# A change to a kernel

A Trainium2 kernel in Tile. Each change is traced through the code before it is run; then its result is given, and at the end why.

## The inputs

From the reference program:

~~~python
D_MODEL = 2048
BATCH = 1
SEQ = 512
DEPTH = 1
DEC_BATCH = 1
DEC_SEQ = 256
PAST_LEN = 128
MIX_WIDTH = D_MODEL
ATTN_HEAD_DIM = 128
ATTN_WIDTH = MIX_WIDTH // 2
ATTN_HEADS = ATTN_WIDTH // ATTN_HEAD_DIM
DILATED_PATTERNS = ((128, 1), (512, 4), (2048, 16))
ATTN_BLOCK = 64
DN_KEY_DIM = 128
DN_VAL_DIM = 128
DN_VAL_WIDTH = MIX_WIDTH - ATTN_WIDTH
DN_HEADS = DN_VAL_WIDTH // DN_VAL_DIM
DN_KEY_WIDTH = DN_HEADS * DN_KEY_DIM
DN_CONV_CH = 2 * DN_KEY_WIDTH + DN_VAL_WIDTH
CONV_WIDTH = 5
CHUNK = 64
N_DIR = 2
PROJ_SIZES = (ATTN_WIDTH, ATTN_WIDTH, ATTN_WIDTH, ATTN_WIDTH,
              DN_KEY_WIDTH, DN_KEY_WIDTH, DN_VAL_WIDTH, DN_VAL_WIDTH,
              N_DIR * DN_HEADS, N_DIR * DN_HEADS)
PROJ_WIDTH = sum(PROJ_SIZES)
NORM_EPS = 1e-6
NEG_BIG = -1e30
kernel_name = 'hybrid_dilated_attn_gated_deltanet_encoder'
_drawn_inputs = setup_inputs
def setup_inputs(seed: int = 0) -> dict:
    key = jax.random.key(seed)
    ks = jax.random.split(key, 11)
    f32 = jnp.float32
    x_prompt = jax.random.normal(ks[0], (BATCH, SEQ, D_MODEL), f32)
    x_sample = jax.random.normal(ks[1], (DEC_BATCH, DEC_SEQ, D_MODEL), f32)
    norm_in_gain = 1.0 + 0.02 * jax.random.normal(ks[2], (DEPTH, D_MODEL), f32)
    w_in = jax.random.normal(ks[3], (DEPTH, D_MODEL, PROJ_WIDTH), f32) * (D_MODEL ** -0.5)
    conv_w = jax.random.normal(ks[4], (DEPTH, CONV_WIDTH, DN_CONV_CH), f32) * (CONV_WIDTH ** -0.5)
    a_log = jnp.log(jax.random.uniform(ks[5], (DEPTH, N_DIR, DN_HEADS), f32, minval=1.0, maxval=16.0))
    dt = jnp.exp(jax.random.uniform(ks[6], (DEPTH, N_DIR, DN_HEADS), f32,
                                    minval=float(np.log(1e-3)), maxval=float(np.log(1e-1))))
    dt_bias = dt + jnp.log(-jnp.expm1(-dt))
    delta_norm_gain = 1.0 + 0.02 * jax.random.normal(ks[7], (DEPTH, DN_VAL_DIM), f32)
    w_out = jax.random.normal(ks[8], (DEPTH, MIX_WIDTH, D_MODEL), f32) * (MIX_WIDTH ** -0.5)
    final_norm_gain = 1.0 + 0.02 * jax.random.normal(ks[9], (D_MODEL,), f32)
    return {'x_prompt': x_prompt, 'x_sample': x_sample, 'norm_in_gain': norm_in_gain, 'w_in': w_in,
            'conv_w': conv_w, 'a_log': a_log, 'dt_bias': dt_bias, 'delta_norm_gain': delta_norm_gain,
            'w_out': w_out, 'final_norm_gain': final_norm_gain}
def setup_inputs(seed=0):
    import zlib
    import numpy as np
    out = dict(_drawn_inputs(seed))
    spreads = {}
    factors = {'norm_in_gain': 4.217, 'delta_norm_gain': 6.963, 'final_norm_gain': 2.786}
    for name, (base, spread) in spreads.items():
        noise = np.random.default_rng([zlib.crc32(name.encode()), seed]).standard_normal(out[name].shape)
        drawn = base * np.exp(spread * noise) if base else spread * noise
        out[name] = jnp.asarray(drawn.astype(out[name].dtype))
    for name, factor in factors.items():
        out[name] = (out[name] * factor).astype(out[name].dtype)
    return out
~~~

## The kernel

This version passes the check below. Parts that the changes do not touch are left out, as marked.

~~~python
import numpy as np
import concourse.bass as bass
import concourse.tile as tile
from concourse import mybir
F32 = mybir.dt.float32
F32R = mybir.dt.float32r
AF = mybir.ActivationFunctionType
ALU = mybir.AluOpType
AX = mybir.AxisListType
PSUM = bass.MemoryType.PSUM
WPRI = 1500
WBUF = (2, 4)
SUB = lambda nc: nc.vector
P = 128
D = 2048
NK = 16
T = 768
TP, TS = 512, 256
NT = T // P
HALF = T // 2
NH = 8
EPS = 1e-6
DK_SCALE = 128.0 ** -0.5
C_ID, C_GT, C_LT, C_LE, C_GE, C_ONE, C_NF, C_NB = [i * P for i in range(8)]
def constants():
    m = np.arange(P)[:, None]
    i = np.arange(P)[None, :]
    f = np.float32
    neg = f(-1e30)
    return np.concatenate([
        (m == i), (m > i), (m < i), (m <= i), (m >= i), np.ones((P, P)),
        np.where(i < m, neg, 0), np.where(i > m, neg, 0),
    ], axis=1).astype(f)
def bias_tables():
    delta = np.arange(896)[None, :] - 384 - np.arange(P)[:, None]
    a = np.abs(delta)
    cnt = sum(((a % d == 0) & (a <= 64 * d)).astype(np.int64) for d in (1, 4, 16))
    lncnt = np.where(cnt > 0, np.log(np.maximum(cnt, 1)), -1e30)
    return np.stack([lncnt - 2.0 ** -(h + 1) * a for h in range(NH)]).astype(np.float32)
MARK=[]
def MK(label,i):
    MARK.append((label,getattr(i,"name",None) or i.ins.name))
    return i
def encoder_kernel(tc, xT, wt, wab, wo, convw, gain, dngain, fgain, alog, dtb, cst, tabs, yT, dbg=None):
    nc = tc.nc
    V, A, G, PE, SY = nc.vector, nc.scalar, nc.gpsimd, nc.tensor, nc.sync
    dbg = dbg or {}
    mixD = tc.dram_tile([NK, P, T], F32, name="mixD")
    with (
        tc.tile_pool(name="cp", bufs=1) as cp,
        tc.tile_pool(name="xp", bufs=1) as xp,
        tc.tile_pool(name="wp", bufs=1) as wp,
        tc.tile_pool(name="pm", bufs=4, space=PSUM) as pm,
        tc.tile_pool(name="pd", bufs=4, space=PSUM) as pd,
    ):
        def side_ps(name):
            return pd.tile([P, 512], F32, tag="sd", name=name)
        def const(c, n, name, dt=F32):
            t = cp.tile([P, n], F32, name=name)
            SY.dma_start(t, cst[:, c:c + n])
            return t
        g_in = cp.tile([P, NK], F32, name="g_in")
        SY.dma_start(g_in, gain)
        def wsplit(src, name):
            with tc.high_priority(offset=WPRI):
                ws = wp.tile([P, 512], F32, tag="wst", name="st" + name, bufs=WBUF[0])
                SY.dma_start(ws, src)
                r = []
                for j in (0, 1):
                    c = slice(256 * j, 256 * j + 256)
                    hi = wp.tile([P, 256], F32R, tag="whi", name=f"hi{name}{j}", bufs=WBUF[1])
                    A.copy(hi, ws[:, c])
                    lo = wp.tile([P, 256], F32R, tag="wlo", name=f"lo{name}{j}", bufs=WBUF[1])
                    V.tensor_tensor(out=lo, in0=ws[:, c], in1=hi.bitcast(F32), op=ALU.subtract)
                    r.append((hi, lo))
            return r
        xh, xl = [None] * NK, [None] * NK
        def xtiles(k, what):
            xh[k] = xp.tile([P, T], F32R, tag=f"xh{k}", name=f"xh_{what}{k}")
            xl[k] = xp.tile([P, T], F32R, tag=f"xl{k}", name=f"xl_{what}{k}")
        def kstep(ps, hi, lo, c0, m, k, first, last):
            for h in (0, 1):
                PE.matmul(ps[h][:m, :HALF], hi[:, c0:c0 + m], xh[k][:, h * HALF:(h + 1) * HALF], start=first, stop=False)
            for h in (0, 1):
                PE.matmul(ps[h][:m, :HALF], hi[:, c0:c0 + m], xl[k][:, h * HALF:(h + 1) * HALF], start=False, stop=False)
            for h in (0, 1):
                PE.matmul(ps[h][:m, :HALF], lo[:, c0:c0 + m], xh[k][:, h * HALF:(h + 1) * HALF], start=False, stop=last)
        def acc_pair(name):
            return [pm.tile([P, 512], F32, tag="mm", name=f"mm{name}_{h}") for h in (0, 1)]
        rB = cp.tile([P, T], F32, name="rB")
        eps_t = cp.tile([P, 1], F32, name="eps_t")
        V.memset(eps_t, EPS)
        def rms_rows(acc, out, ones):
            for h in (0, 1):
                s = slice(h * HALF, (h + 1) * HALF)
                pr = side_ps(f"rms{h}")
                PE.matmul(pr[:, :HALF], ones, acc[:, s], start=True, stop=True)
                A.activation(out[:, s], pr[:, :HALF], AF.Ln, bias=eps_t, scale=1.0 / D)
            A.activation(out, out, AF.Exp, scale=-0.5)
        with tc.tile_pool(name="sp", bufs=1) as sp:
            KB = 256
            TAGS = dict(f768=(3 * KB, 2), kq=(6 * KB, 2), AT=(6 * KB, 1), intra=(6 * KB, 2), XT=(6 * KB, 1), DN=(896, 1),
                        PB=(4 * KB, 1), PBT=(4 * KB, 1), dec=(2 * KB, 1), ktok=(3 * KB, 2), vtok=(3 * KB, 2),
                        oacc=(3 * KB, 1), cacc=(T + 4, 1), tmp=(256, 1), T3=(384, 1))
            def st(tag, shape, name, dt=F32):
                n, bufs = TAGS[tag]
                t = sp.tile([P, n], dt, tag=tag, name=name, bufs=bufs)
                w = int(np.prod(shape))
                v = t[:, :w]
                if len(shape) == 2:
                    v = v.rearrange("p (a b) -> p a b", a=shape[0])
                elif len(shape) == 3:
                    v = v.rearrange("p (a b c) -> p a b c", a=shape[0], b=shape[1])
                return v
            def f768(name):
                return st("f768", (T,), name)
            ps_k0 = acc_pair("k0")
            ps_ab = [side_ps("ab0"), side_ps("ab1")]
            xacc = f768("xacc")
            spots = ("AT", "intra", "XT", "kq", "kq", "oacc", "ktok", "vtok")
            hab = None
            for k in range(NK):
                xst = st(spots[k % 8], (T,), f"xst{k}")
                SY.dma_start(xst, xT[k])
                if k == 0:
                    wst = st("dec", (512,), "wab")
                    SY.dma_start(wst, wab)
                    hab = [st("PB", (512,), "habh", F32R), st("PBT", (512,), "habl", F32R)]
                    A.copy(hab[0], wst)
                    V.tensor_tensor(out=hab[1], in0=wst, in1=hab[0].bitcast(F32), op=ALU.subtract)
                if k % 4 == 0:
                    hk = wsplit(wt[40][:, k * P:(k + 4) * P], f"k0_{k}")
                xtiles(k, "x")
                A.mul(xh[k], xst, g_in[:, k:k + 1])
                V.scalar_tensor_tensor(out=xl[k], in0=xst, scalar=g_in[:, k:k + 1], in1=xh[k].bitcast(F32),
                                       op0=ALU.mult, op1=ALU.subtract)
                if k == 0:
# ... lines 138 to 141 left out
                kstep(ps_k0, *hk[k % 4 // 2], (k % 2) * P, P, k, k == 0, k == NK - 1)
                kstep(ps_ab, *hab, k * 32, 32, k, k == 0, k == NK - 1)
            ident = const(C_ID, P, "ident")
            mgl = st("oacc", (2, P), "mgl")
# ... lines 146 to 150 left out
            cw = cp.tile([P, 24, 5], F32, name="cw")
            SY.dma_start(cw, convw)
            dng = cp.tile([P, 1], F32, name="dng")
            SY.dma_start(dng, dngain)
            L_r, id_r = [], None
            for nm, m in (("gt", m_gt), ("lt", m_lt)):
                t = cp.tile([P, P], F32R, name="r_" + nm)
                A.copy(t, m)
                L_r.append(t)
            id_r = cp.tile([P, P], F32R, name="id_r")
            A.copy(id_r, ident)
            negm = cp.tile([P, 2, P], F32R, name="negm")
# ... lines 163 to 167 left out
            SH = [P, 2, NT, NH]
            def gt(name, dt=F32, shape=SH):
                return cp.tile(shape, dt, name=name)
            scr = st("AT", (6, 2 * NT * NH), "scr")
            def gtmp(j):
                return scr[:, j].rearrange("p (d t h) -> p d t h", d=2, t=NT)
            abs_ = f768("abs_")
            for h in (0, 1):
                s = slice(h * HALF, (h + 1) * HALF)
                V.tensor_tensor(out=abs_[:32, s], in0=ps_ab[h][:32, :HALF], in1=rB[:32, s], op=ALU.mult)
            pg = side_ps("pg")
            for t in range(NT):
                PE.transpose(pg[:, t * 32:(t + 1) * 32], abs_[:32, t * P:(t + 1) * P], ident[:32, :32])
# ... lines 181 to 189 left out
            db16 = cp.tile([P, 2, NH], F32, name="db16")
            SY.dma_start(db16.rearrange("p d h -> p (d h)"), dtb.partition_broadcast(P))
            al16 = cp.tile([P, 2, NH], F32, name="al16")
# ... lines 193 to 214 left out
            V.tensor_tensor(out=glo, in0=gg, in1=ghi.bitcast(F32), op=ALU.subtract)
            pg2 = side_ps("pg2")
            nd = NT * NH
            for d in (0, 1):
# ... lines 219 to 225 left out
            expo = cp.tile([P, 2 * NT], F32, name="expo")
# ... lines 227 to 232 left out
            for i in (0,):
                c = cp.tile([P, T + 8], F32, name=f"cin{i}")
                V.memset(c[:, 0:2], 0.0)
                V.memset(c[:, 514:518], 0.0)
                V.memset(c[:, 774:776], 0.0)
                cins.append(c)
            def project(f, post):
                ps = acc_pair(f"f{f}")
                for q in range(4):
                    hl = wsplit(wt[f][:, q * 512:(q + 1) * 512], f"f{f}_{q}")
                    for kk in range(4):
                        k = q * 4 + kk
                        kstep(ps, *hl[kk // 2], (kk % 2) * P, P, k, k == 0, k == NK - 1)
                    if q == 3:
                        post(ps)
                    yield
            n_cin = [0]
            def conv_silu(ps, ctile, dst_p, dst_s):
# ... lines 251 to 263 left out
            def normed(ps, dst, scale=None):
                for h in (0, 1):
                    s = slice(h * HALF, (h + 1) * HALF)
                    if scale is None:
                        V.tensor_tensor(out=dst[:, s], in0=ps[h][:, :HALF], in1=rB[:, s], op=ALU.mult)
                    else:
                        V.scalar_tensor_tensor(out=dst[:, s], in0=ps[h][:, :HALF], scalar=scale, in1=rB[:, s],
                                               op0=ALU.mult, op1=ALU.mult)
            gates = {}
            def gate_post(key):
                def post(ps):
                    g = f768("gate" + key)
                    normed(ps, g)
                    A.activation(g, g, AF.Silu)
                    gates[key] = g
                return post
            tiles6 = ((0, 4), (4, 6))
            def delta_phase():
                dp = sp
                PB = st("PB", (32, 32), "PB")
                PBT = st("PBT", (32, 32), "PBT")
                G.memset(PB, 0.0)
                G.memset(PBT, 0.0)
                XT = st("XT", (2, NT, P), "XT")
                G.memset(XT, 0.0)
                DN = st("DN", (2, NT, 64), "DN")
                G.memset(DN, 0.0)
                DA = [tc.dram_tile([2, 4, NT, 32, 32], F32, name=f"DA{i}") for i in (0, 1)]
                DX = [tc.dram_tile([2, 4, NT, 32, 32], F32, name=f"DX{i}") for i in (0, 1)]
                DD = [tc.dram_tile([2, 4, NT, 32, 32], F32, name=f"DD{i}") for i in (0, 1)]
                kqs, vts = {}, {}
                def q_post(h, slot):
                    def post(ps):
                        if h not in kqs:
                            kqs[h] = st("kq", (NT, 2, P), f"kq{h}")
                        kq = kqs[h]
                        conv_silu(ps, (8 + h) if slot == 0 else h, kq[:, 0:4, slot, :], kq[:, 4:6, slot, :])
                    return post
                def v_post(h):
                    def post(ps):
                        v = f768(f"vT{h}")
                        vts[h] = v
                        v3 = v.rearrange("p (t i) -> p t i", i=P)
                        conv_silu(ps, 16 + h, v3[:, 0:4], v3[:, 4:6])
                    return post
                def side(h):
                    kq, vT = kqs[h], vts[h]
                    ktok = st("ktok", (NT, P), f"ktok{h}")
                    vtok = st("vtok", (NT, P), f"vtok{h}")
                    ss = dp.tile([P, 2 * NT], F32, tag="ss", name=f"ss{h}", bufs=2)
                    for slot in (0, 1):
                        for t0, t1 in tiles6:
                            n = t1 - t0
                            pk = side_ps(f"tr{h}_{slot}{t0}")
                            for t in range(t0, t1):
                                MK(("trk",h),PE.transpose(pk[:, (t - t0) * P:(t - t0 + 1) * P], kq[:, t, slot, :], ident))
                            if slot == 0:
                                A.copy(ktok[:, t0:t1].rearrange("p t i -> p (t i)"), pk[:, :n * P])
                            for t in range(t0, t1):
                                jk = sp.tile([P, P], F32, tag="junk", name=f"jk{h}_{slot}{t}", bufs=1)
                                A.activation(jk, pk[:, (t - t0) * P:(t - t0 + 1) * P], AF.Square,
                                             accum_out=ss[:, slot * NT + t:slot * NT + t + 1])
                            yield
                    V.tensor_scalar(out=ss, in0=ss, scalar1=EPS, scalar2=None, op0=ALU.add)
                    pw = dp.tile([P, 2 * NT], F32, tag="pw", name=f"pw{h}", bufs=2)
                    G.tensor_tensor(out=pw, in0=ss, in1=expo, op=ALU.pow)
                    rk2 = dp.tile([P, NT], F32, tag="rk2", name=f"rk2{h}", bufs=2)
                    V.reciprocal(rk2, ss[:, :NT])
                    rho = dp.tile([P, 2, NT], F32, tag="rho", name=f"rho{h}", bufs=2)
                    nrho = dp.tile([P, 2, NT], F32, tag="nrho", name=f"nrho{h}", bufs=2)
                    rhoe = dp.tile([P, 2, NT], F32, tag="rhoe", name=f"rhoe{h}", bufs=2)
                    V.tensor_tensor(out=rho, in0=beta[:, :, :, h], in1=rk2.unsqueeze(1).to_broadcast([P, 2, NT]), op=ALU.mult)
                    V.tensor_scalar(out=nrho, in0=rho, scalar1=-1.0, scalar2=None, op0=ALU.mult)
                    V.tensor_tensor(out=rhoe, in0=rho, in1=eglm[:, :, :, h], op=ALU.mult)
                    for t0, t1 in tiles6:
                        n = t1 - t0
                        pk = side_ps(f"trv{h}_{t0}")
                        for t in range(t0, t1):
                            PE.transpose(pk[:, (t - t0) * P:(t - t0 + 1) * P], vT[:, t * P:(t + 1) * P], ident)
                        V.tensor_tensor(out=vtok[:, t0:t1], in0=pk[:, :n * P].rearrange("p (t i) -> p t i", i=P),
                                        in1=pw[:, t0:t1].unsqueeze(2).to_broadcast([P, n, P]), op=ALU.mult)
                        yield
                    AT = st("AT", (2, NT, P), f"AT{h}")
                    intra = st("intra", (2, NT, P), f"in{h}")
                    for t0 in range(0, NT, 2):
                        rhl = []
                        for d in (0, 1):
                            rh = dp.tile([P, 2, P], F32R, tag="rh", name=f"rh{h}_{t0}{d}", bufs=1)
                            rl = dp.tile([P, 2, P], F32R, tag="rl", name=f"rl{h}_{t0}{d}", bufs=1)
                            rhl.append((rh, rl))
                            for tt in (0, 1):
                                for dst, gv in ((rh, ghi), (rl, glo)):
                                    G.tensor_scalar(out=dst[:, tt], in0=m_in[d],
                                                    scalar1=gv.bitcast(F32)[:, d, t0 + tt, h:h + 1], scalar2=1.0,
                                                    op0=ALU.mult, op1=ALU.mult)
                        pdc = side_ps(f"dc{h}_{t0}")
                        for d in (0, 1):
                            s = slice(2 * d * P, 2 * (d + 1) * P)
# ... lines 362 to 365 left out
                        A.activation(dec.rearrange("p d t i -> p (d t i)"), pdc, AF.Exp)
                        pq = side_ps(f"kk{h}_{t0}").rearrange("p (t s i) -> p t s i", t=2, s=2)
                        for tt in (0, 1):
                            MK(("kk",h),PE.matmul(pq[:, tt], kq[:, t0 + tt, 0, :], kq[:, t0 + tt], start=True, stop=True))
                        for d in (0, 1):
                            for tt in (0, 1):
# ... lines 372 to 374 left out
                        for d in (0, 1):
                            V.tensor_tensor(out=intra[:, d, t0:t0 + 2], in0=pq[:, :, 1], in1=dec[:, d], op=ALU.mult)
                        yield
                    da, dx, dd = DA[h % 2], DX[h % 2], DD[h % 2]
                    for b in range(4):
# ... lines 380 to 384 left out
                    E = SUB(nc)
# ... lines 386 to 399 left out
                    for d in (0, 1):
                        for b in range(4):
                            r = slice(32 * b, 32 * b + 32)
                            SY.dma_start(XT[r, d, :, r], dx[d, b].rearrange("t j i -> j t i"))
                            if b in ((0, 1, 2), (1, 2, 3))[d]:
                                c = 32 * (b % 2)
                                SY.dma_start(DN[r, d, :, c:c + 32], dd[d, b].rearrange("t j i -> j t i"))
                    yield
                    p1 = side_ps(f"m1_{h}")
                    p1v = p1[:, :NT * 32].rearrange("p (t i) -> p t i", i=32)
                    B = lambda n: slice(32 * n, 32 * n + 32)
# ... lines 411 to 416 left out
                    A.copy(T1, p1v)
                    yield
                    py = side_ps(f"m2_{h}")
                    pyt = py[:, :NT * 32].rearrange("p (t i) -> p t i", i=32)
                    pyn = side_ps(f"m2n_{h}")[:, :NT * 32].rearrange("p (t i) -> p t i", i=32)
                    for t in range(NT):
                        for g in (0, 1):
                            lo_, hi_ = B(2 * g), B(2 * g + 1)
                            PE.matmul(pyt[lo_, t], T1[hi_, t], XT[hi_, 0, t, hi_], start=True, stop=True)
                            PE.matmul(pyt[hi_, t], T1[lo_, t], XT[lo_, 1, t, lo_], start=True, stop=True)
                        PE.matmul(pyn[B(1), t], XT[B(1), 0, t, B(1)], T1[B(1), t], start=True, stop=True)
                        PE.matmul(pyn[B(2), t], XT[B(2), 1, t, B(2)], T1[B(2), t], start=True, stop=True)
                    A.copy(DN[B(1), 0, :, 0:32], pyn[B(1)])
                    A.copy(DN[B(2), 1, :, 32:64], pyn[B(2)])
                    for g in (0, 1):
                        lo_, hi_ = B(2 * g), B(2 * g + 1)
                        V.tensor_copy(XT[lo_, 0, :, hi_], pyt[lo_])
                        V.tensor_copy(XT[hi_, 1, :, lo_], pyt[hi_])
                    yield
                    p3 = side_ps(f"m3_{h}")[:, :NT * 64].rearrange("p (t i) -> p t i", i=64)
                    U, W = slice(0, 64), slice(64, 128)
                    for t in range(NT):
                        PE.matmul(p3[W, t], AT[U, 0, t, W], DN[U, 0, t], start=True, stop=True)
                        PE.matmul(p3[U, t], AT[W, 1, t, U], DN[W, 1, t], start=True, stop=True)
                    T3 = st("T3", (NT, 64), f"T3_{h}")
                    A.copy(T3, p3)
                    yield
                    p4 = side_ps(f"m4_{h}")[:, :NT * 64].rearrange("p (t i) -> p t i", i=64)
                    for t in range(NT):
                        MK(("m4",h),PE.matmul(p4[U, t], T3[W, t], XT[W, 0, t, W], start=True, stop=True))
                        PE.matmul(p4[W, t], T3[U, t], XT[U, 1, t, U], start=True, stop=True)
                    V.tensor_copy(XT[U, 0, :, W], p4[U])
                    V.tensor_copy(XT[W, 1, :, U], p4[W])
                    yield
                    if h == 0 and "XT" in dbg:
                        SY.dma_start(dbg["XT"], XT)
                        SY.dma_start(dbg["AT"], AT)
                        SY.dma_start(dbg["intra"], intra)
                        SY.dma_start(dbg["kq"], kq)
                    oacc = st("oacc", (NT, P), f"oa{h}")
                    seen = set()
                    chains = [dict(d=d, ts=ts if d == 0 else ts[::-1], S=None, c=ci)
                              for ci, (ts, d) in enumerate(((list(range(4)), 0), (list(range(4)), 1), ([4, 5], 0), ([4, 5], 1)))]
                    for s in range(4):
                        live = [c for c in chains if s < len(c["ts"])]
                        for c in live:
                            d, t = c["d"], c["ts"][s]
                            c["nm"] = f"{h}_{d}_{t}"
                            if s == 0:
                                c["R"] = vtok[:, t]
                                continue
                            pk = side_ps("ks" + c["nm"])
                            c["pk"] = pk
                            PE.matmul(pk[:, :P], kq[:, t, 0, :], c["S"], start=True, stop=True)
                            PE.matmul(pk[:, P:2 * P], kq[:, t, 1, :], c["S"], start=True, stop=True)
                            R = dp.tile([P, P], F32, tag="R", name="R" + c["nm"], bufs=2)
                            V.scalar_tensor_tensor(out=R, in0=pk[:, :P], scalar=negegc[:, d, t, h:h + 1], in1=vtok[:, t],
                                                   op0=ALU.mult, op1=ALU.add)
                            c["R"] = R
                            sc = egc[:, d, t, h:h + 1]
                            if t in seen:
                                V.scalar_tensor_tensor(out=oacc[:, t], in0=pk[:, P:2 * P], scalar=sc, in1=oacc[:, t],
                                                       op0=ALU.mult, op1=ALU.add)
                            else:
                                A.mul(oacc[:, t], pk[:, P:2 * P], sc)
                                seen.add(t)
                            yield
                        for c in live:
                            d, t = c["d"], c["ts"][s]
                            pY = side_ps("Y" + c["nm"])
                            MK(("Y",h),PE.matmul(pY[:, :P], XT[:, d, t], c["R"], start=True, stop=True))
                            z = dp.tile([P, P], F32, tag="z", name="z" + c["nm"], bufs=2)
                            A.mul(z, pY[:, :P], rho[:, d, t:t + 1])
                            c["z"] = z
                            if s < len(c["ts"]) - 1:
                                z2 = dp.tile([P, P], F32, tag="z2", name="z2" + c["nm"], bufs=2)
                                V.tensor_scalar(out=z2, in0=pY[:, :P], scalar1=rhoe[:, d, t:t + 1], scalar2=None, op0=ALU.mult)
                                c["z2"] = z2
                            yield
                            pO = side_ps("O" + c["nm"])
                            if s < len(c["ts"]) - 1:
                                PE.matmul(pO[:, P:2 * P], ktok[:, t], c["z2"], start=True, stop=True)
                            PE.matmul(pO[:, :P], intra[:, d, t], z, start=True, stop=True)
                            if s < len(c["ts"]) - 1:
                                if s == 0:
                                    Sn = dp.tile([P, P], F32, tag=f"S{c['c']}", name="S" + c["nm"], bufs=1)
                                    A.copy(Sn, pO[:, P:2 * P])
                                else:
                                    Sn = c["S"]
                                    V.scalar_tensor_tensor(out=Sn, in0=Sn, scalar=egl[:, d, t, h:h + 1],
                                                           in1=pO[:, P:2 * P], op0=ALU.mult, op1=ALU.add)
                                c["S"] = Sn
                            if t in seen:
                                V.tensor_tensor(out=oacc[:, t], in0=oacc[:, t], in1=pO[:, :P], op=ALU.add)
                            else:
                                A.copy(oacc[:, t], pO[:, :P])
                                seen.add(t)
                            yield
                    mo = dp.tile([P, NT], F32, tag="mo", name=f"mo{h}", bufs=2)
                    for t in range(NT):
                        jk = sp.tile([P, P], F32, tag="junk", name=f"jo{h}_{t}", bufs=1)
                        A.activation(jk, oacc[:, t], AF.Square, accum_out=mo[:, t:t + 1])
                    cq = dp.tile([P, NT], F32, tag="cq", name=f"cq{h}", bufs=2)
                    V.tensor_scalar(out=cq, in0=pw[:, NT:], scalar1=DK_SCALE, scalar2=None, op0=ALU.mult)
                    V.tensor_tensor(out=mo, in0=mo, in1=cq, op=ALU.mult)
                    V.tensor_tensor(out=mo, in0=mo, in1=cq, op=ALU.mult)
                    V.tensor_scalar(out=mo, in0=mo, scalar1=1.0 / P, scalar2=EPS, op0=ALU.mult, op1=ALU.add)
                    G.tensor_tensor(out=mo, in0=mo, in1=expo[:, NT:], op=ALU.pow)
                    V.tensor_tensor(out=mo, in0=mo, in1=cq, op=ALU.mult)
                    V.tensor_tensor(out=oacc, in0=oacc, in1=mo.unsqueeze(2).to_broadcast([P, NT, P]), op=ALU.mult)
                    yield
                    while ("d", h) not in gates_ready():
                        yield
                    g = gates.pop(f"d{h}")
                    mx = g
                    for t0, t1 in tiles6:
                        n = t1 - t0
                        po = side_ps(f"tro{h}_{t0}")
                        for t in range(t0, t1):
                            MK(("tro",h),PE.transpose(po[:, (t - t0) * P:(t - t0 + 1) * P], oacc[:, t], ident))
                        V.scalar_tensor_tensor(out=mx[:, t0 * P:t1 * P], in0=po[:, :n * P], scalar=dng[:, 0:1],
                                               in1=g[:, t0 * P:t1 * P], op0=ALU.mult, op1=ALU.mult)
                        yield
                    MK(("mix",h),SY.dma_start(mixD[NH + h], mx))
                return q_post, v_post, side
            def gates_ready():
                return {(k[0], int(k[1:])) for k in gates}
            def attn_phase():
                qkv = {}
                def post_of(h, what):
                    def post(ps):
                        if what == "v":
                            t = f768(f"av{h}")
                        elif what == "q":
                            qkv[h, "qk"] = st("kq", (2, T), f"aqk{h}")
                            t = qkv[h, "qk"][:, 0]
                        else:
                            t = qkv.pop((h, "qk"))[:, 1]
                        normed(ps, t, DK_SCALE if what == "q" else None)
                        qkv[h, what] = t
                    return post
                def side(h):
                    qT, kT, vT = (qkv.pop((h, w)) for w in "qkv")
                    tab = st("DN", (896,), f"tab{h}")
                    SY.dma_start(tab, tabs[h])
                    Vt = st(("ktok", "vtok")[h % 2], (NT, P), f"Vt{h}")
                    ou = st("oacc", (T,), f"ou{h}")
                    for t0, t1 in tiles6:
                        n = t1 - t0
                        pv = side_ps(f"av{h}_{t0}")
                        for t in range(t0, t1):
                            PE.transpose(pv[:, (t - t0) * P:(t - t0 + 1) * P], vT[:, t * P:(t + 1) * P], ident)
                        A.copy(Vt[:, t0:t1].rearrange("p t i -> p (t i)"), pv[:, :n * P])
                        yield
                    for t0, t1 in tiles6:
                        n = t1 - t0
                        w = n * P
                        if n == 4:
                            PTs = [st("AT", (2, w), f"PTa{h}"), st("intra", (2, w), f"PTb{h}")]
                        else:
                            PTs = [st("XT", (2, w), f"PTc{h}")]
                        def scores(qi):
                            t = t0 + qi
                            pS = side_ps(f"S{h}_{t}")
                            PE.matmul(pS[:, :w], qT[:, t * P:(t + 1) * P], kT[:, t0 * P:t1 * P], start=True, stop=True)
                            s = st(("PB", "PBT", "dec")[(h * NT + t) % 3], (512,), f"s{h}_{t}")
                            m = sp.tile([P, 4], F32, tag="m", name=f"m{h}_{t}", bufs=3)
                            o = 384 - P * qi
                            V.tensor_tensor_reduce(out=s[:, :w], in0=pS[:, :w], in1=tab[:, o:o + w], scale=1.0, scalar=-3e38,
                                                   op0=ALU.add, op1=ALU.max, accum_out=m[:, 0:1])
                            V.tensor_scalar(out=m[:, 1:2], in0=m[:, 0:1], scalar1=-1.0, scalar2=None, op0=ALU.mult)
                            A.activation(s[:, :w], s[:, :w], AF.Exp, bias=m[:, 1:2], accum_out=m[:, 2:3])
                            V.reciprocal(m[:, 3:4], m[:, 2:3])
                            V.tensor_scalar(out=s[:, :w], in0=s[:, :w], scalar1=m[:, 3:4], scalar2=None, op0=ALU.mult)
                            return s
                        def flip(qi, s):
                            pT = side_ps(f"T{h}_{t0}_{qi}")
                            for kj in range(n):
                                PE.transpose(pT[:, kj * P:(kj + 1) * P], s[:, kj * P:(kj + 1) * P], ident)
                            for j, PT in enumerate(PTs):
                                A.copy(PT[:, :, qi * P:(qi + 1) * P],
                                       pT[:, 2 * j * P:2 * (j + 1) * P].rearrange("p (k i) -> p k i", i=P))
                        prev = None
                        for qi in range(n):
                            s = scores(qi)
                            yield
                            if prev is not None:
                                flip(*prev)
                                yield
                            prev = (qi, s)
                        flip(*prev)
                        yield
                        pO = side_ps(f"o{h}_{t0}")
                        for kj in range(n):
                            PE.matmul(pO[:, :w], Vt[:, t0 + kj], PTs[kj // 2][:, kj % 2], start=(kj == 0), stop=(kj == n - 1))
                        A.copy(ou[:, t0 * P:t1 * P], pO[:, :w])
                        yield
                    while ("a", h) not in gates_ready():
                        yield
                    g = gates.pop(f"a{h}")
                    mx = g
                    V.tensor_tensor(out=mx, in0=ou, in1=g, op=ALU.mult)
                    SY.dma_start(mixD[h], mx)
                    yield
                return post_of, side
            sides = []
            def advance(n):
                for _ in range(n):
                    if not sides:
                        return
                    if next(sides[0], StopIteration) is StopIteration:
                        sides.pop(0)
            def drain():
                while sides:
                    advance(1)
            def run(f, post, n):
                for _ in project(f, post):
                    advance(n)
            q_post, v_post, dside = delta_phase()
            q_post(0, 0)(ps_k0)
            SD, SA = 6, 4
            post_of, aside = attn_phase()
            late = None
            for h in range(NH):
                if h:
                    run(40 + h, q_post(h, 0), SD)
                run(32 + h, q_post(h, 1), SD)
                run(48 + h, v_post(h), SD)
                sides.append(dside(h))
                if h:
                    run(56 + h - 1, gate_post(f"d{h - 1}"), SD)
            for h in range(NH):
                run(h, post_of(h, "q"), SA)
                run(8 + h, post_of(h, "k"), SA)
                run(16 + h, post_of(h, "v"), SA)
                sides.append(aside(h))
                if h == 0:
                    run(56 + NH - 1, gate_post(f"d{NH - 1}"), SA)
                else:
                    run(24 + h - 1, gate_post(f"a{h - 1}"), SA)
            run(24 + NH - 1, gate_post(f"a{NH - 1}"), SA)
            drain()
            korder = [NH + i for i in range(NH)] + list(range(NH))
            first = [acc_pair("o0"), acc_pair("o1")]
            for i, k in enumerate(korder):
                ms = f768(f"mst{k}")
                SY.dma_start(ms, mixD[k])
                xtiles(k, "m")
                A.copy(xh[k], ms)
                V.tensor_tensor(out=xl[k], in0=ms, in1=xh[k].bitcast(F32), op=ALU.subtract)
                if i % 4 == 0:
                    hl = [wsplit(wo[n][:, i * P:(i + 4) * P], f"o{n}_{i}") for n in (0, 1)]
                for n in (0, 1):
                    kstep(first[n], *hl[n][i % 4 // 2], (i % 2) * P, P, k, i == 0, i == NK - 1)
        if "mix" in dbg:
            SY.dma_start(dbg["mix"], mixD)
        with tc.tile_pool(name="op", bufs=1) as op:
            fg = op.tile([P, NK], F32, name="fg")
            SY.dma_start(fg, fgain)
            yacc = op.tile([P, T], F32, name="yacc")
            ys = []
            for n in range(NK):
                res = op.tile([P, T], F32, tag="res", name=f"res{n}", bufs=2)
# ... lines 680 to 689 left out
                y = op.tile([P, T], F32, tag=f"y{n}", name=f"y{n}")
                ys.append(y)
                for h in (0, 1):
                    s = slice(h * HALF, (h + 1) * HALF)
# ... lines 694 to 699 left out
            rF = op.tile([P, T], F32, name="rF")
# ... lines 701 to 704 left out
def layout(i):
# ... lines 706 to 709 left out
    c = np.ascontiguousarray
    return {
        "xT": c(x.T.reshape(NK, P, T)),
        "wt": c(w[:, :8192].reshape(NK, P, 64, P).transpose(2, 1, 0, 3).reshape(64, P, D)),
# ... lines 714 to 724 left out
def kernel(**inputs):
    import concourse.bacc as bacc
    from concourse.bass_utils import run_bass_kernel_spmd
    arrays = layout(inputs)
    nc = bacc.Bacc("TRN2", target_bir_lowering=False, num_devices=1)
    aps = {n: nc.dram_tensor("in_" + n, a.shape, F32, kind="ExternalInput").ap() for n, a in arrays.items()}
    yT = nc.dram_tensor("out_yT", (NK, P, T), F32, kind="ExternalOutput").ap()
    with tile.TileContext(nc) as tc:
        encoder_kernel(tc, **aps, yT=yT)
    r = run_bass_kernel_spmd(nc, [{"in_" + n: a for n, a in arrays.items()}], core_ids=[0])
    y = r.results[0]["out_yT"].reshape(D, T).T
    return np.ascontiguousarray(y[:TP]).reshape(1, TP, D), np.ascontiguousarray(y[TP:]).reshape(1, TS, D)
~~~

## The check

Each version is built for the chip and then run in the instruction-level simulator with its race detector on. The run must end, and the outputs must be finite and agree with the reference within bounds. A version can fail by a data race, a semaphore race, a deadlock, NaN or inf, wrong values, a read of memory that it has not written, or a refusal by the build. The simulator fills memory that was never written with NaN and refuses most reads of bytes that still belong to an earlier tile. Tile gives a tile its slot at its first write; tiles of one tag take their slots in the order in which the code first writes them, while other ready work may be reordered; a deadlock over slots is found when the kernel is built.

## Change 1, to the kernel above

~~~diff
--- before.py
+++ after.py
@@ -53,8 +53,8 @@
         tc.tile_pool(name="pm", bufs=4, space=PSUM) as pm,
         tc.tile_pool(name="pd", bufs=4, space=PSUM) as pd,
     ):
-        def side_ps(name):
-            return pd.tile([P, 512], F32, tag="sd", name=name)
+        def side_ps(name, tag="sa"):
+            return pd.tile([P, 512], F32, tag=tag, name=name, bufs=2)
         def const(c, n, name, dt=F32):
             t = cp.tile([P, n], F32, name=name)
             SY.dma_start(t, cst[:, c:c + n])
@@ -291,7 +291,7 @@
                 DA = [tc.dram_tile([2, 4, NT, 32, 32], F32, name=f"DA{i}") for i in (0, 1)]
                 DX = [tc.dram_tile([2, 4, NT, 32, 32], F32, name=f"DX{i}") for i in (0, 1)]
                 DD = [tc.dram_tile([2, 4, NT, 32, 32], F32, name=f"DD{i}") for i in (0, 1)]
-                kqs, vts = {}, {}
+                kqs, vts, scan_in = {}, {}, {}
                 def q_post(h, slot):
                     def post(ps):
                         if h not in kqs:
@@ -453,6 +453,11 @@
                         SY.dma_start(dbg["AT"], AT)
                         SY.dma_start(dbg["intra"], intra)
                         SY.dma_start(dbg["kq"], kq)
+                    scan_in[h] = (kq, ktok, vtok, XT, intra, rho, rhoe, pw)
+                def scan(h):
+                    while h not in scan_in:
+                        yield
+                    kq, ktok, vtok, XT, intra, rho, rhoe, pw = scan_in.pop(h)
                     oacc = st("oacc", (NT, P), f"oa{h}")
                     seen = set()
                     chains = [dict(d=d, ts=ts if d == 0 else ts[::-1], S=None, c=ci)
@@ -465,7 +470,7 @@
                             if s == 0:
                                 c["R"] = vtok[:, t]
                                 continue
-                            pk = side_ps("ks" + c["nm"])
+                            pk = side_ps("ks" + c["nm"], "sb")
                             c["pk"] = pk
                             PE.matmul(pk[:, :P], kq[:, t, 0, :], c["S"], start=True, stop=True)
                             PE.matmul(pk[:, P:2 * P], kq[:, t, 1, :], c["S"], start=True, stop=True)
@@ -483,7 +488,7 @@
                             yield
                         for c in live:
                             d, t = c["d"], c["ts"][s]
-                            pY = side_ps("Y" + c["nm"])
+                            pY = side_ps("Y" + c["nm"], "sb")
                             MK(("Y",h),PE.matmul(pY[:, :P], XT[:, d, t], c["R"], start=True, stop=True))
                             z = dp.tile([P, P], F32, tag="z", name="z" + c["nm"], bufs=2)
                             A.mul(z, pY[:, :P], rho[:, d, t:t + 1])
@@ -493,7 +498,7 @@
                                 V.tensor_scalar(out=z2, in0=pY[:, :P], scalar1=rhoe[:, d, t:t + 1], scalar2=None, op0=ALU.mult)
                                 c["z2"] = z2
                             yield
-                            pO = side_ps("O" + c["nm"])
+                            pO = side_ps("O" + c["nm"], "sb")
                             if s < len(c["ts"]) - 1:
                                 PE.matmul(pO[:, P:2 * P], ktok[:, t], c["z2"], start=True, stop=True)
                             PE.matmul(pO[:, :P], intra[:, d, t], z, start=True, stop=True)
@@ -531,14 +536,14 @@
                     mx = g
                     for t0, t1 in tiles6:
                         n = t1 - t0
-                        po = side_ps(f"tro{h}_{t0}")
+                        po = side_ps(f"tro{h}_{t0}", "sb")
                         for t in range(t0, t1):
                             MK(("tro",h),PE.transpose(po[:, (t - t0) * P:(t - t0 + 1) * P], oacc[:, t], ident))
                         V.scalar_tensor_tensor(out=mx[:, t0 * P:t1 * P], in0=po[:, :n * P], scalar=dng[:, 0:1],
                                                in1=g[:, t0 * P:t1 * P], op0=ALU.mult, op1=ALU.mult)
                         yield
                     MK(("mix",h),SY.dma_start(mixD[NH + h], mx))
-                return q_post, v_post, side
+                return q_post, v_post, side, scan
             def gates_ready():
                 return {(k[0], int(k[1:])) for k in gates}
             def attn_phase():
@@ -590,7 +595,7 @@
                             V.tensor_scalar(out=s[:, :w], in0=s[:, :w], scalar1=m[:, 3:4], scalar2=None, op0=ALU.mult)
                             return s
                         def flip(qi, s):
-                            pT = side_ps(f"T{h}_{t0}_{qi}")
+                            pT = side_ps(f"T{h}_{t0}_{qi}", "sb")
                             for kj in range(n):
                                 PE.transpose(pT[:, kj * P:(kj + 1) * P], s[:, kj * P:(kj + 1) * P], ident)
                             for j, PT in enumerate(PTs):
@@ -606,7 +611,7 @@
                             prev = (qi, s)
                         flip(*prev)
                         yield
-                        pO = side_ps(f"o{h}_{t0}")
+                        pO = side_ps(f"o{h}_{t0}", "sb")
                         for kj in range(n):
                             PE.matmul(pO[:, :w], Vt[:, t0 + kj], PTs[kj // 2][:, kj % 2], start=(kj == 0), stop=(kj == n - 1))
                         A.copy(ou[:, t0 * P:t1 * P], pO[:, :w])
@@ -619,20 +624,19 @@
                     SY.dma_start(mixD[h], mx)
                     yield
                 return post_of, side
-            sides = []
+            sides = ([], [])
             def advance(n):
                 for _ in range(n):
-                    if not sides:
-                        return
-                    if next(sides[0], StopIteration) is StopIteration:
-                        sides.pop(0)
+                    for q in sides:
+                        if q and next(q[0], StopIteration) is StopIteration:
+                            q.pop(0)
             def drain():
-                while sides:
+                while sides[0] or sides[1]:
                     advance(1)
             def run(f, post, n):
                 for _ in project(f, post):
                     advance(n)
-            q_post, v_post, dside = delta_phase()
+            q_post, v_post, dside, dscan = delta_phase()
             q_post(0, 0)(ps_k0)
             SD, SA = 6, 4
             post_of, aside = attn_phase()
@@ -642,14 +646,15 @@
                     run(40 + h, q_post(h, 0), SD)
                 run(32 + h, q_post(h, 1), SD)
                 run(48 + h, v_post(h), SD)
-                sides.append(dside(h))
+                sides[0].append(dside(h))
+                sides[1].append(dscan(h))
                 if h:
                     run(56 + h - 1, gate_post(f"d{h - 1}"), SD)
             for h in range(NH):
                 run(h, post_of(h, "q"), SA)
                 run(8 + h, post_of(h, "k"), SA)
                 run(16 + h, post_of(h, "v"), SA)
-                sides.append(aside(h))
+                sides[1].append(aside(h))
                 if h == 0:
                     run(56 + NH - 1, gate_post(f"d{NH - 1}"), SA)
                 else:
~~~

### Trace

1. The diff in order.
 - `side_ps` gains a `tag` argument, default "sa", and passes `bufs=2`. Pool `pd` goes from one tag "sd" with four slots to "sa" and "sb" with two each.
 - `scan_in` is a new dict.
 - `side(h)` now ends by storing `(kq, ktok, vtok, XT, intra, rho, rhoe, pw)`; the rest becomes generator `scan(h)`.
 - `ks`, `Y`, `O`, `tro` in the scan, and `T`, `o` in attention, use "sb".
 - `delta_phase` also returns `scan`.
 - `sides` becomes two queues; `advance` steps the head of each.
 - `dside` goes to queue 0; `dscan` and `aside` go to queue 1.

2. PSUM space. Each `[P, 512]` F32 tile is 2 KiB per partition, one bank. `pm` has tag "mm" with 4 slots; `pd` has 2 + 2. That is 8 banks, which is what the Trainium skill's PSUM page gives per partition, so the allocation fits. `bufs=` on `tile()` is already used by `sp.tile(..., bufs=bufs)`.

3. Names in `scan`. It reads `kq, ktok, vtok, XT, intra, rho, rhoe, pw` from the dict, and `dp`, `expo`, `egc`, `egl`, `negegc`, `dng`, `ident` and `gates` from enclosing scopes. `while h not in scan_in: yield` holds it until `side(h)` has emitted everything. No name is missing.

4. Does `side(h+1)` overwrite the single `XT` before `scan(h)` reads it? `side` steps: 4 for the k/q transposes, 2 for v, 3 for `t0` in 0, 2, 4, then the `XT` DMAs in step 10 + H, where H counts any yields in the left-out lines. After that come four more steps and the end, 15 + H in all.
 `scan`: s=0 gives 8 yields, s=1 gives 4 + 8, s=2 and s=3 give 2 + 4 each, 32 in total; the last `XT` read lies before that.
 Head 0: appended, then 12 quarters × 6 = 72 advances before `dside(1)` is appended. The last `XT` read is emitted by about 47 + H and the next `XT` write at or after 82 + H, if the hidden yields precede the DMAs. A middle head has 96 advances between appends; `scan(h-1)` waits for gate d(h-1) until about 18 advances into that, but its `XT` reads are behind it by then. The program order is right, and Tile makes the dependencies from it.

5. Other shared tags. `oacc` has one slot and is only used from queue 1, which is serial. `kq`, `ktok`, `vtok`, `intra`, `rho`, `pw` have two slots, one head apart. `junk` is never read. Attention's `AT`, `intra`, `XT`, `DN`, `PB` tiles are written by `aside`, which queue 1 runs after `scan(7)`, hence after `side(7)`. These hold.

6. "sa" inside `side`. `pdc` and `pq` are two tiles; `pdc` is released by the `Exp` into `dec`, and `pq` by the products with `dec`. `py` and `pyn` fill both slots, are read by copies into `XT` and `DN`, and need no third PSUM tile. In attention `pv` and `pS` are "sa", each consumed by copy or reduce. In the scan, `pk` tiles of s=1 for four chains are each read by the V and A instructions emitted beside them, so two "sb" slots cycle. `pO` needs z from `pY`, already evacuated. No cycle here.

7. "sa" in the opening section, where every call keeps the default tag:
 `ps_ab = [side_ps("ab0"), side_ps("ab1")]`
 Both tiles are written from `kstep(ps_ab, *hab, k * 32, 32, k, k == 0, k == NK - 1)`, k = 0 through 15. They are first written at k = 0 and take both "sa" slots. Their readers are
 `V.tensor_tensor(out=abs_[:32, s], in0=ps_ab[h][:32, :HALF], in1=rB[:32, s], op=ALU.mult)`.
 So each slot comes free only after that multiply, which needs `rB`.

8. Who writes `rB`? The printed helper is `rms_rows(acc, out, ones)`. It calls `pr = side_ps(f"rms{h}")` for h = 0, 1, runs `PE.matmul(pr[:, :HALF], ones, acc[:, s], ...)`, takes `Ln` from `pr` into `out[:, s]`, then `Exp`. The call itself is in left-out lines between the k loop and `abs_`. The helper takes a whole-T accumulator, `xacc` is that accumulator, and `rB` must be written before `abs_` reads it. The diff touches none of those lines, so the call keeps tag "sa".

9. Could `rms0` precede `ab0`? The sum of squares needs `xacc` over all 16 k tiles, and the allocation of `xacc` stands just before the loop that fills it. Step k emits `kstep(ps_ab, ...)` at k = 0, long before the sum is complete. Tiles of one tag are first written in code order: ab0, ab1, rms0, rms1.
 Slots by hand: before, "sd" had four, with ab0 → 0, ab1 → 1, rms0 → 2, rms1 → 3. After, "sa" has two, with ab0 → 0, ab1 → 1, rms0 → none free.

10. Follow the wait. The first matmul into `rms0` waits for the release of ab0 or ab1. The release of ab0 waits for the `abs_` multiply. That waits for `rB`, which waits for `Ln` from `rms0`. The other slot is the same: ab1's reader needs the second half of `rB`, and the final `Exp` over all of `out` needs both halves. "sb" has two idle banks, but no tile tagged "sa" may use them. The cycle is closed and depends on no timing.

11. Remaining opening tiles: `pg` and `pg2` come after `abs_` and are not reached. `acc_pair("k0")` is in `pm` and holds two of its four slots; it offers `rms` nothing.

12. Weighing. The two-queue interleaving looks risky around `XT`, but the step counts keep the reads ahead of the next writes. The fault met first is the split of four PSUM slots into 2 + 2 while ab0 and ab1 stay live across the `rms` tiles. The one left-out link is the `rms_rows` call that fills `rB`, and the printed helper and reader leave little room for another. A slot deadlock found at the build is the forecast.

Verdict before the run: it deadlocks (chance of passing: 4 in 100).

### Result

The version deadlocked.

~~~text
DeadlockException: Deadlock detected!
Tile tab0_9993 (needed by I-9994, InstDMACopy from kernel.py::566) is waiting for a slot of tag 'DN' of pool 'sp' (bufs=1); all of that tag's slots are held by DN_557.
Tile rms0_475 (needed by I-476, InstMatmult from kernel.py::97) is waiting for a slot of tag 'sa' of pool 'pd' (bufs=2); all of that tag's slots are held by ab0_83, ab1_84.
Tile mmf48_0_726 (needed by I-738, InstMatmult from kernel.py::83) is waiting for a slot of tag 'mm' of pool 'pm' (bufs=4); all of that tag's slots are held by mmf32_0_577, mmf32_1_578, mmk0_0_81, mmk0_1_82.
Tile hif48_20_798 (needed by I-799, InstTensorCopy from kernel.py::72) is waiting for a slot of tag 'whi' of pool 'wp' (bufs=4); all of that tag's slots are held by hif48_00_730, hif48_01_734, hif48_10_764, hif48_11_768.
Tile stf41_0_878 (needed by I-879, InstDMACopy from kernel.py::67) is waiting for a slot of tag 'wst' of pool 'wp' (bufs=2); all of that tag's slots are held by stf48_2_796, stf48_3_830.
If the tiles on a line above must be live at the same time, raise bufs= for their tag or give some of them another tag.
  line 737, in kernel: with tile.TileContext(nc) as tc:
~~~

## Trying a fix

Steps 7 to 10 found it: rms0_475 lacks an "sa" slot while ab0_83 and ab1_84 hold both. The same 2 + 2 split also traps the scan at s=1: ks tiles three and four hold "sb" awaiting `R` slots, which only `Y` frees. Both places are mended.

~~~diff
--- before.py
+++ after.py
@@ -116,5 +116,5 @@
                 return st("f768", (T,), name)
             ps_k0 = acc_pair("k0")
-            ps_ab = [side_ps("ab0"), side_ps("ab1")]
+            ps_ab = [side_ps("ab0", "sb"), side_ps("ab1", "sb")]
             xacc = f768("xacc")
             spots = ("AT", "intra", "XT", "kq", "kq", "oacc", "ktok", "vtok")
@@ -463,6 +463,6 @@
                     chains = [dict(d=d, ts=ts if d == 0 else ts[::-1], S=None, c=ci)
                               for ci, (ts, d) in enumerate(((list(range(4)), 0), (list(range(4)), 1), ([4, 5], 0), ([4, 5], 1)))]
-                    for s in range(4):
-                        live = [c for c in chains if s < len(c["ts"])]
+                    for s, live in [(s, [c for c in chains[j:j + 2] if s < len(c["ts"])])
+                                    for s in range(4) for j in (0, 2)]:
                         for c in live:
                             d, t = c["d"], c["ts"][s]
~~~

With ab0 and ab1 in "sb", "sa" is free for rms0 and rms1. Chains taken in pairs need two `ks` and two `R` tiles before their `Y` products, which fits both tags. The pairs touch different `t`, so each `oacc` order stays, and the scan still yields 32 times. No SBUF or PSUM is added. Left-out lines that use `side_ps`, and slots shared by the two queues, remain the risk. Chance of passing: 87 in 100.

The patched version passed the check.

The run confirms that the two hunks together pass; neither was run alone, so the scan's cycle rests on counting, and the patched version was not run on a chip. For the check, the patch cures the fault and keeps the split tags and both queues. It gives up having four chains' `ks` tiles ahead of the first `Y`: chains now go in pairs. A larger `bufs=` on `R` would be another place to break the scan's cycle, at the cost of SBUF. The 32 yields named with the patch are those of the scan's loop over `s`; after that loop the scan yields at least three times more.

## Why change 1 failed

A tile takes its slot at its first write, and tiles of one tag are first written in code order. When every slot of a tag is held by a tile whose release needs a later tile of that tag, none of the slots comes free. In the kernel before the change, the third and fourth "sd" slots served the `rms` tiles.

For the scan the rule spans two tags: a full "sb" and a full `R` each wait for the other. Before the change, the `ks` tiles waiting for `R` left two of the four slots for `Y`.

On a chip. The build stops while the instructions are being ordered, so no program exists and nothing reaches a chip.

The trace in hindsight. The forecast was right. Steps 7 to 10 decided it, and the message confirms the held tiles; steps 8 and 9 rested on the left-out `rms_rows` call and on left-out lines that fill `xacc`, a doubt the result settles. Step 6 is false in "so two "sb" slots cycle" and "No cycle here": at s = 1 the code writes four `R` tiles before the first `Y`, against `bufs=2`. The trace missed that second deadlock, which no run showed by itself; the patched version has it removed. Step 5 is false in "`oacc` has one slot and is only used from queue 1": `mgl` and the `xst` staging use it in the opening section, harmlessly. The counts in step 4 hold, where "32 in total" is read as the loop over `s` and not as the whole scan.

To carry over. When one PSUM tag is split into smaller ones, count for each new tag the tiles live before the first release, following what each release waits for, including other tags with few slots such as `R`. Do this for set-up code that keeps the default tag as well as for the lines edited.
